# A change to a kernel

A Trainium2 kernel in raw Bass. Each change is traced through the code before it is run; then its result is given, and at the end why.

## The inputs

From the reference program:

~~~python
D_MODEL = 1024
BATCH = 1
SEQ = 512
DEPTH = 2
N_META = 16
HG_HEADS = 8
HG_KDIM = 128
HG_VDIM = 128
HG_WIDTH = HG_HEADS * HG_VDIM
HG_QK_WIDTH = HG_HEADS * HG_KDIM
CHUNK = 16
AT_HEADS = 8
AT_HEAD_DIM = 64
AT_WIDTH = AT_HEADS * 2 * AT_HEAD_DIM
MIX_WIDTH = HG_WIDTH + AT_WIDTH
Q_BLOCK = 128
ROPE_THETA = 10000.0
NORM_EPS = 1e-6
F_FLOOR = 1e-30
IN_COLS = (HG_QK_WIDTH, HG_QK_WIDTH, HG_QK_WIDTH, HG_WIDTH, HG_WIDTH,
           AT_WIDTH, AT_WIDTH, AT_WIDTH, AT_WIDTH)
IN_WIDTH = 9216
kernel_name = "hymba_hgrn2_diffattn_encoder"
_drawn_inputs = setup_inputs
def setup_inputs(seed: int = 0) -> dict:
    key = jax.random.key(seed)
    ks = jax.random.split(key, 10)
    f32 = jnp.float32
    return {
        "x": jax.random.normal(ks[0], (BATCH, SEQ, D_MODEL), f32),
        "meta_tokens": jax.random.normal(ks[1], (N_META, D_MODEL), f32),
        "norm_g": 1.0 + 0.02 * jax.random.normal(ks[2], (DEPTH, D_MODEL), f32),
        "w_in": jax.random.normal(ks[3], (DEPTH, D_MODEL, IN_WIDTH), f32) * D_MODEL ** -0.5,
        "hg_lb_logits": jax.random.normal(ks[4], (DEPTH, 2, HG_QK_WIDTH), f32),
        "hg_norm_g": 1.0 + 0.02 * jax.random.normal(ks[5], (DEPTH, HG_VDIM), f32),
        "diff_lambda": 0.1 * jax.random.normal(ks[6], (DEPTH, 4, AT_HEAD_DIM), f32),
        "diff_subln_g": 1.0 + 0.02 * jax.random.normal(ks[7], (DEPTH, 2 * AT_HEAD_DIM), f32),
        "w_out": jax.random.normal(ks[8], (DEPTH, MIX_WIDTH, D_MODEL), f32) * MIX_WIDTH ** -0.5,
        "final_norm_g": 1.0 + 0.02 * jax.random.normal(ks[9], (D_MODEL,), f32),
    }
def setup_inputs(seed=0):
    import zlib
    import numpy as np
    out = dict(_drawn_inputs(seed))
    spreads = {}
    factors = {'hg_norm_g': 4.737, 'diff_subln_g': 6.23, 'final_norm_g': 2.855}
    for name, (base, spread) in spreads.items():
        noise = np.random.default_rng([zlib.crc32(name.encode()), seed]).standard_normal(out[name].shape)
        drawn = base * np.exp(spread * noise) if base else spread * noise
        out[name] = jnp.asarray(drawn.astype(out[name].dtype))
    for name, factor in factors.items():
        out[name] = (out[name] * factor).astype(out[name].dtype)
    return out
~~~

## The kernel

This version passes the check below. Parts that the changes do not touch are left out, as marked.

~~~python
import math
from contextlib import ExitStack
import concourse.bass as bass
import numpy as np
from concourse import mybir
P = 128
DEPTH = 2
D_MODEL = 1024
N_META = 16
SEQ = 512
T = N_META + SEQ
HALF = T // 2
HG_HEADS = 8
AT_HEADS = 8
AT_HEAD_DIM = 64
HEADS = HG_HEADS + AT_HEADS
KT = D_MODEL // P
IN_TILES = 9216 // P
OUT_TILES = D_MODEL // P
NORM_EPS = 1e-6
F_FLOOR = 1e-30
ROPE_THETA = 10000.0
N_CHUNKS = SEQ // P
LEVELS = 8
META_LEVELS = 5
HG_TILES = ("zf", "zb", "q", "v", "g")
AT_TILES = ("aq", "ak", "av", "ag")
LAST = DEPTH - 1
SCALED = ("zf", "zb", "q", "v", "g", "av", "ag")
REAL_ONLY = ("q", "g", "aq", "ag", "outA", "outB", "outC")
STAGE_USE = {"zf": 0, "zb": 1, "g": 2, "aq": 0, "ak": 1, "ag": 2}
TOTALS_AT = {}
# ... lines 33 to 36 left out
TOTALS = _at
EARLY_TILES = 4
EARLY_K = KT - 1
def layer_units():
    units = []
    for c in range(HEADS):
        units += [(what, c, i, c - 1) for i, what in enumerate(HG_TILES if c < HG_HEADS else AT_TILES)]
        if c == HG_HEADS + 1:
            units += [("outA", c, j, c - 1) for j in range(OUT_TILES)]
    units += [("outB", HEADS, j, HEADS - 1) for j in range(EARLY_TILES)]
    units += [("outB", HEADS, j, HEADS) for j in range(EARLY_TILES, EARLY_TILES + 2)]
    units += [("outC", HEADS, 0, HEADS)]
    return units + [("outB", HEADS, j, HEADS) for j in range(EARLY_TILES + 2, OUT_TILES)]
UNITS = layer_units()
LAYER_UNITS = len(UNITS)
FIRST_UNIT = {c: next(i for i, u in enumerate(UNITS) if u[1] == c and u[0] != "outA") for c in range(HEADS)}
OUT_A_END = max(i for i, u in enumerate(UNITS) if u[0] == "outA") + 1
OUT_B = UNITS.index(("outB", HEADS, 0, HEADS - 1))
OUT_LATE = OUT_B + EARLY_TILES
OUT_C = OUT_LATE + 2
TILE_ORDER = (EARLY_TILES, EARLY_TILES + 1, *range(EARLY_TILES), *range(EARLY_TILES + 2, OUT_TILES))
CUT_AFTER = {OUT_C: range(EARLY_TILES + 2), OUT_C + 1: (EARLY_TILES + 2,), OUT_C + 2: (EARLY_TILES + 3,)}
TURN_KEYS = LEVELS + 1
HG_STEPS = LEVELS + 5
KF, KB, QB, QF = range(4)
TURNS = LEVELS - 1
READY = LEVELS + 1
AT_STEPS = 2 * 6 + 1
HG_FEED = (2, 3, 3, 3, 3, 3, 4, 4, 3, 3, 3, 4, 2)
AT_FEED = (3, 3, 3, 2, 2, 3, 2, 3, 2, 3, 2, 2, 2)
LAST_FEED = (3, 3, 3, 3, 2, 2, 2, 2, 2, 2, 2, 1, 1)
STACK_AFTER = {FIRST_UNIT[c] + (12 if c == HG_HEADS + 1 else 6): c - HG_HEADS for c in range(HG_HEADS, HEADS)}
def steps_of(c):
    return HG_STEPS if c < HG_HEADS else AT_STEPS
def mix_step(c):
    return HG_STEPS - 2 if c < HG_HEADS else 2 if c == HG_HEADS else 3
def stack_steps(l, c):
    last = 2 * query_chunks(l) - 1
    return (LEVELS, TURN_KEYS + 1) if c < HG_HEADS else (last, last + 1)
def low_steps(l, c):
    last = 2 * query_chunks(l) - 1
    return (TURN_KEYS + 1, TURN_KEYS + 2) if c < HG_HEADS else (last + 1, last + 1)
def share_fed(c, s):
    shares = HG_FEED if c < HG_HEADS else AT_FEED if c < HEADS - 1 else LAST_FEED
    return sum(shares[:s + 1]) / sum(shares)
def fed_units(c):
    fed = [i for i, u in enumerate(UNITS) if u[3] == c]
    return fed[0], fed[-1] + 1
def pieces_per_unit(c):
    return EARLY_K if c == HEADS - 1 else KT
def fed_pieces(c):
    first, end = fed_units(c)
    pieces = [(i, k) for i in range(first, end) for k in range(pieces_per_unit(c))]
    if c == HEADS - 1:
        late = EARLY_K - 1
        two_units = [p for p in pieces if p[0] < first + 2]
        pieces = [p for p in two_units if p[1] < late] + [p for p in two_units if p[1] == late] + \
            pieces[len(two_units):]
    return pieces
def pieces_by(c, s):
    if s < 0:
        return 0
    first, last = fed_units(c)
    pieces = (last - first) * pieces_per_unit(c)
    return round(share_fed(c, s) * pieces)
def units_after(c, s):
    earlier, now = pieces_by(c, s - 2), pieces_by(c, s - 1)
    last = {i: at for at, (i, _) in enumerate(fed_pieces(c))}
    return [i for i, at in last.items() if earlier <= at < now]
def unit_of(tile):
    return next(i for i, u in enumerate(UNITS) if u[0] == "outB" and u[2] == tile)
def short(l, what):
    return l == LAST and what in REAL_ONLY
def query_chunks(l):
    return N_CHUNKS + (l < LAST)
def before(a, full, per):
    return full * min(a, LAST * per) + (full - 1) * max(a - LAST * per, 0)
def turned(n):
    return before(n, 2, HEADS)
def gated_by(l, what, c):
    at = l * (3 * HG_HEADS + AT_HEADS)
    if what == "ag":
        return at + 3 * HG_HEADS + c - HG_HEADS + 1
    return at + 3 * c + STAGE_USE[what] + 1
def units_left(c):
    return units_after(c, steps_of(c)) if c >= 0 else ()
def landed():
    steps = {}
    for c in range(HEADS):
        for s in range(steps_of(c) + 1):
            for i in units_after(c, s):
                steps[i] = HG_STEPS * c + s
    return steps
LANDED = landed()
def raised():
    steps, taken = {}, set()
    for i, at in sorted(LANDED.items()):
        while at in taken:
            at += 1
        steps[i] = at
        taken.add(at)
    return steps
RAISED = raised()
def late_by(c, s, steps):
    return [i for i in LANDED if LANDED[i] + steps.get(UNITS[i][0], steps["any"]) == HG_STEPS * c + s]
def units_taken(c, s):
    return late_by(c, s, {"av": 0 if c == HG_HEADS else 1, "any": 0})
def units_gated(c, s):
    return [i for i in late_by(c, s, {"any": 1}) if UNITS[i][0] in ("zf", "zb", "g", "ag")]
def units_raised(c, s):
    return [i for i in RAISED if RAISED[i] == HG_STEPS * c + s]
def units_cut(c, s):
    return [i for i in RAISED if RAISED[i] + 1 == HG_STEPS * c + s]
def units_followed(c, s):
    wide = c == HG_HEADS
    return late_by(c, s, {"ak": 2 if wide else 1, "ag": 2 if wide else 3, "outA": 0, "outB": 0, "any": 2})
def split_turn(c, i):
    return c == HG_HEADS or c > HG_HEADS + 1 and UNITS[i][0] == "ak"
def turns_finished(c, s):
    return [i for i in units_followed(c, s - 1) if UNITS[i][0] in ("aq", "ak") and split_turn(c + 1, i)]
def encoder_trunk(nc, x_t, w_units, norm_g, lb_logits, hg_gain, lambdas, at_gain, final_g,
                  level_masks, identity, rope, out_t):
# ... lines 159 to 161 left out
    ALU = mybir.AluOpType
    ACT = mybir.ActivationFunctionType
    X = mybir.AxisListType.X
    N_RAW = 2
    N_CUT = 3
    ctx = ExitStack()
    with ctx:
        def sb(name, shape, dt=f32):
            return ctx.enter_context(nc.sbuf_tensor(name, shape, dt))
        def sem(name):
            return ctx.enter_context(nc.semaphore(name))
# ... lines 173 to 192 left out
        lam = sb("lam", [P, DEPTH])
        stage = sb("stage", [P, 2, 2, T])
        gate_f = sb("gate_f", [P, 3, T])
        totals = sb("totals", [P, 2, TOTALS])
# ... lines 197 to 220 left out
        minus_half = sb("minus_half", [P, N_CHUNKS + 1])
        mixed_t = sb("mixed_t", [P, T])
        sq = mixed_t
        rms_inv = sb("rms_inv", [P, T])
        eps_count = sb("eps_count", [P, 1])
        warm = sb("warm", [P, 1])
        neg_max = sb("neg_max", [P, 2, 2])
        row_sum = sb("row_sum", [P, 2, 2])
        row_inv = sb("row_inv", [P, 2, 2])
        proj = [ctx.enter_context(nc.psum_tensor(f"proj{i}", [P, 2, 512], f32)) for i in range(2)]
        pair = ctx.enter_context(nc.psum_tensor("pair", [P, 2, 512], f32))
        main = ctx.enter_context(nc.psum_tensor("main", [P, 512], f32))
        meta = ctx.enter_context(nc.psum_tensor("meta", [P, 512], f32))
        consts_in = sem("consts_in")
        masks_in = sem("masks_in")
        tables_in = sem("tables_in")
        x_in = [sem(f"x_in{k}") for k in range(KT)]
        gain_in = sem("gain_in")
        raw_in = [sem(f"raw_in{i}") for i in range(N_RAW)]
        out_stored = sem("out_stored")
        ones_set = sem("ones_set")
        pads_set = sem("pads_set")
        hi_cut = sem("hi_cut")
        lo_cut = sem("lo_cut")
        unit_done = sem("unit_done")
        evacuated = [sem(f"evacuated{i}") for i in range(2)]
        stage_read = sem("stage_read")
        qk_ready = sem("qk_ready")
        k_widened = sem("k_widened")
        k_copied = sem("k_copied")
        q_copied = sem("q_copied")
        level_done = sem("level_done")
        level_read = sem("level_read")
        meta_read = sem("meta_read")
        v_turned = sem("v_turned")
        v_ready = sem("v_ready")
        k_turned = sem("k_turned")
        k_ready = sem("k_ready")
        kv_done = sem("kv_done")
        states_ready = sem("states_ready")
        o_done = sem("o_done")
        sq_ready = sem("sq_ready")
        o_taken = sem("o_taken")
        o_inv_ready = sem("o_inv_ready")
        o_scaled = sem("o_scaled")
        o_turned = sem("o_turned")
        pool_step = sem("pool_step")
        root_ready = sem("root_ready")
        mixed = sem("mixed")
        mix_hi_ready = sem("mix_hi_ready")
        mix_lo_ready = sem("mix_lo_ready")
        s_done = sem("s_done")
        max_ready = sem("max_ready")
        exp_done = sem("exp_done")
        p_ready = sem("p_ready")
# ... lines 276 to 298 left out
        def tile_order(l):
            return TILE_ORDER if l > 0 else tuple(range(KT))
        def wait_tile(eng, n, k):
            tile = tile_order(n)[k]
            if n == 0:
                eng.wait_ge(x_in[tile], 16)
            elif tile < EARLY_TILES - 1:
                eng.wait_ge(last_added, (n - 1) * (EARLY_TILES - 1) + tile + 1)
            else:
                t = (n - 1) * LAYER_UNITS + (OUT_C if tile == EARLY_TILES - 1 else unit_of(tile))
                eng.wait_ge(evacuated[t % 2], evac_count(t))
        halves = (slice(0, HALF), slice(HALF, T))
        comps = (slice(0, AT_HEAD_DIM), slice(AT_HEAD_DIM, P))
        both = slice(0, HALF)
        def chunk(c):
            return slice(N_META + c * P, N_META + (c + 1) * P)
        def evac_count(t):
            return t // 2 + 1
        def last_out(l, j):
            return pair if j % 2 == 0 else proj[(l * LAYER_UNITS + OUT_C) % 2]
        def squares(j):
            return slice((j % N_CHUNKS) * P, (j % N_CHUNKS + 1) * P)
        def two(ap):
            return ap.rearrange("p (h n) -> p h n", h=2)
        def block_half(x, m, half):
            first = 0 if m < N_META else N_META
            return x[:, :, first:T].rearrange("p a (b h m) -> p a b h m", h=2, m=m)[:, :, :, half, :]
        def block_totals(a, m, half):
            n = (T if m <= N_META else SEQ) // m
            skip = 1 if m == N_META else 0
            src = gate_f[:, a, 0:T] if m == 1 else \
                totals[:, a, TOTALS_AT[m] + skip:TOTALS_AT[m] + n]
            return src.rearrange("p a (b h) -> p a b h", h=2)[:, :, :, half]
        def grown(l, what, bank):
            return bank[:, 0, 0:SEQ] if short(l, what) else bank[:, :, both]
        def rows_of(l, what, x):
            return x[:, N_META:T] if short(l, what) else two(x)
        def tokens(l, what):
            return slice(N_META if short(l, what) else 0, T)
        def normed(n):
            return slice(N_META if n == DEPTH else 0, T)
        def normed_halves(n):
            return ((0, slice(0, SEQ), normed(n)),) if n == DEPTH else \
                tuple((b, both, keys) for b, keys in enumerate(halves))
        def u_out(k):
            if k < 4:
                return decay[:, k, N_META:T]
            return ops[:, 0, k - 4, N_META:T]
        def halves_of(c, first, m, cols_at, n):
            at = ops[:, c % 2, first, cols_at:cols_at + n]
            return bass.AP(tensor=at.tensor, offset=at.offset,
                           ap=[[8 * T, P], [2 * m, n // (2 * m)], [T + m, 2], [1, m]])
        def moved_halves(c, first, m):
            at = 0 if m < N_META else N_META
            whole = halves_of(c, first, m, at, T - at)
            part, blocks, half, one = whole.ap
            return bass.AP(tensor=whole.tensor, offset=whole.offset, ap=[part, half, blocks, one])
        def facing_totals(m, first):
            at = gate_f[:, :, 0:T] if m == 1 else totals[:, :, TOTALS_AT[m]:TOTALS]
            skip = 1 if m == N_META else 0
            n_pairs = (T if m < N_META else SEQ) // (2 * m)
            across = at.ap[1][0]
            start, stride = (skip + 1, across - 1) if first == KF else (across + skip + 1, -across - 1)
            return bass.AP(tensor=at.tensor, offset=at.offset + start,
                           ap=[at.ap[0], [stride, 2], [2, n_pairs], [0, m]])
        block = ctx.enter_context(nc.Block())
        @block.sync
        def _(sp):
            def stack_other(a):
                sp.wait_ge(stack_lo, 4 * a + 2)
                for comp, rows in enumerate(comps):
                    sp.dma_start(q_stack[comps[1 - comp], comp, :].bitcast(f32), gate_f[rows, 2, :])\
                        .then_inc(stacked, 16)
                sp.wait_ge(stack_hi, 4 * (a + 1))
                for comp, rows in enumerate(comps):
                    sp.dma_start(k_stack[comps[1 - comp], comp, :].bitcast(f32),
                                 k_stack[rows, comp, :].bitcast(f32)).then_inc(stacked, 16)
            sp.dma_start(g_in[:, :, :], norm_g).then_inc(gain_in, 16)
            sp.dma_start(h[:, 0, :], x_t[:, 0, :]).then_inc(x_in[0], 16)
            for u in range(DEPTH * LAYER_UNITS):
                if u == 1:
                    for k in range(1, KT):
                        sp.dma_start(h[:, k, :], x_t[:, k, :]).then_inc(x_in[k], 16)
                if u == N_RAW:
                    for dst, src in ((ident[:, :], identity), (lb[:, :, :], lb_logits), (g_hg[:, :], hg_gain),
                                     (g_at[:, :], at_gain), (g_final[:, :], final_g),
                                     (lam_in[:, :, :, :], lambdas)):
                        sp.dma_start(dst, src).then_inc(consts_in, 16)
                if u == N_RAW + 1:
                    sp.dma_start(masks[:, :, :], level_masks).then_inc(masks_in, 16)
                    sp.dma_start(cos_sin[:, :, :], rope).then_inc(tables_in, 16)
                if u == LAYER_UNITS:
                    sp.wait_ge(stage_read, 3 * HEADS)
                    sp.dma_start(cos_sin[:, :, :], rope).then_inc(tables_in, 16)
                if u >= N_RAW:
                    sp.wait_ge(lo_cut, u - N_RAW + 1)
                sp.dma_start(w_raw[:, u % N_RAW, :, :], w_units[u]).then_inc(raw_in[u % N_RAW], 16)
                if u % LAYER_UNITS in STACK_AFTER:
                    stack_other(u // LAYER_UNITS * AT_HEADS + STACK_AFTER[u % LAYER_UNITS])
            for k in range(KT):
                sp.wait_ge(out_ready, k + 1)
                sp.dma_start(out_t[k], u_out(k)).then_inc(out_stored, 16)
            sp.wait_ge(out_stored, 16 * KT)
        @block.gpsimd
        def _(pool):
            pool.memset(ones[:, :], 1.0).then_inc(ones_set, 1)
            pool.memset(eps_count[:, :], D_MODEL * NORM_EPS).then_inc(ones_set, 1)
            pool.memset(o_sums[:, :], 0.0).then_inc(ones_set, 1)
            pool.memset(minus_half[:, :], -0.5).then_inc(ones_set, 1)
            pool.memset(v_meta[:, :], 0.0).then_inc(pads_set, 1)
            pool.memset(score_meta[:, :], 0.0).then_inc(pads_set, 1)
            pool.memset(cols[:, 7, :], 0.0).then_inc(pads_set, 1)
            pool.memset(o_rows[:, N_CHUNKS, :], 0.0).then_inc(pads_set, 1)
            pool.memset(k_low[:, :, :].bitcast(f32), 0.0).then_inc(pads_set, 1)
            def invert_rms(n):
                pool.wait_ge(sq_ready, n + 1)
                if n > 0:
                    pool.wait_ge(o_scaled, n)
                pool.tensor_scalar(o_inv[:, :], o_sums[:, :], P * NORM_EPS, None, ALU.add)\
                    .then_inc(pool_step, 1)
                pool.wait_ge(pool_step, n + 1)
                pool.tensor_tensor(o_inv[:, :], o_inv[:, :], minus_half[:, :], ALU.pow)\
                    .then_inc(o_inv_ready, 1)
            def cut_mixed(n):
                pool.wait_ge(mix_hi_ready, n + 1)
                ts = tokens(n // HEADS, "outA")
                pool.tensor_tensor(mix_lo[:, n % 8, ts], mixed_t[:, ts],
                                   mix_hi[:, n % 8, ts].bitcast(f32), ALU.subtract)\
                    .then_inc(mix_lo_ready, 1)
# ... lines 428 to 435 left out
        def _(act):
            own = [0]
            first_squares = [0]
            def step(ins):
                own[0] += 1
                ins.then_inc(act_step, 1)
                return own[0]
            def cut_high(u):
                act.wait_ge(raw_in[u % N_RAW], 16 * (u // N_RAW + 1))
                if u >= N_CUT:
                    act.wait_ge(unit_done, u - N_CUT + 1)
                act.activation(w_hi[:, u % N_CUT, :, :], w_raw[:, u % N_RAW, :, :], ACT.Copy)\
                    .then_inc(hi_cut, 1)
            def square_h(n, k):
                wait_tile(act, n, k)
                if k >= 4:
                    act.wait_ge(h_sq_added, n * (KT - 2) + max(k - 4, 1))
                act.activation(decay[:, k % 4, normed(n)], h[:, tile_order(n)[k], normed(n)], ACT.Square)\
                    .then_inc(h_sq, 1)
            def cut_u_high(l, k):
                tile = tile_order(l)[k]
                if k == 0 and l > 0:
                    act.wait_ge(unit_done, (l - 1) * LAYER_UNITS + OUT_B)
                if k == 0 and l == 0:
                    act.wait_ge(dve_step, 1)
                wait_tile(act, l, k)
                act.activation(u_hi[:, tile, :], h[:, tile, :], ACT.Copy, scale=g_in[:, l, tile:tile + 1])\
                    .then_inc(u_hi_ready, 1)
            def root(n):
                act.wait_ge(h_sq_summed, n + 1)
                if n == DEPTH:
                    act.activation(rms_inv[:, normed(n)], pair[:, 0, 0:SEQ], ACT.Sqrt, bias=eps_count[:, :])\
                        .then_inc(root_ready, 1)
                else:
                    act.activation(two(rms_inv[:, :]), pair[:, :, both], ACT.Sqrt, bias=eps_count[:, :])\
                        .then_inc(root_ready, 1)
            def load_root_table():
                step(act.activation(warm[:, :], eps_count[:, :], ACT.Sqrt))
            def raise_next(t):
                if t + N_CUT < DEPTH * LAYER_UNITS:
                    cut_high(t + N_CUT)
            def evacuate(l, i):
                what, c, j, _ = UNITS[i]
                t = l * LAYER_UNITS + i
                if what in ("aq", "ak"):
                    use = (l * HEADS + c) * 3 + STAGE_USE[what]
                    act.wait_ge(unit_done, t + 1)
                    if use >= 2:
                        act.wait_ge(stage_read, use - 1)
                    act.activation(rows_of(l, what, stage[:, use % 2, 0, :]), grown(l, what, proj[t % 2]), ACT.Copy,
                                   scale=AT_HEAD_DIM ** -0.5 if what == "aq" else 1.0)\
                        .then_inc(evacuated[t % 2], 1)
            def gate(l, i):
                what, c, _, _ = UNITS[i]
                t = l * LAYER_UNITS + i
                use = (l * HEADS + c) * 3 + STAGE_USE[what]
                a, b = (stage[:, use % 2, x, tokens(l, what)] for x in range(2))
                if what in ("zf", "zb"):
                    d = 0 if what == "zf" else 1
                    row = d * HG_HEADS + c
                    act.wait_ge(evacuated[t % 2], evac_count(t))
                    w = step(act.activation(b, a, ACT.Sigmoid, scale=-1.0))
                    act.activation(a, a, ACT.Sigmoid).then_inc(gated, 1)
# ... lines 499 to 501 left out
                    act.activation(ops[:, c % 2, (KF, KB)[d], :], b, ACT.Copy,
                                   scale=one_minus_lb[:, l, row:row + 1]).then_inc(k_scaled, 1)
                elif what in ("g", "ag"):
                    act.wait_ge(evacuated[t % 2], evac_count(t))
                    if what == "g":
                        act.activation(a, b, ACT.Sigmoid).then_inc(gated, 1)
                    else:
                        act.activation(a, b, ACT.Tanh, scale=0.5).then_inc(gated, 1)
            def copy_v(n):
                act.wait_ge(v_turned, n + 1)
                step(act.activation(v_main[:, :, :], main[:, :].rearrange("p (c n) -> p c n", c=4), ACT.Copy))
                act.activation(v_meta[0:N_META, :], meta[0:N_META, 0:P], ACT.Copy).then_inc(v_ready, 1)
            def scale_output(n):
                act.wait_ge(o_inv_ready, n + 1)
                chunks = query_chunks(n // HEADS)
                for j in range(chunks):
                    rows = P if j < N_CHUNKS else N_META
                    ins = act.activation(o_rows[0:rows, j, :], o_rows[0:rows, j, :], ACT.Copy,
                                         scale=o_inv[0:rows, j:j + 1])
                    if j < chunks - 1:
                        step(ins)
                    else:
                        ins.then_inc(o_scaled, 1)
            def copy_diagonal(g):
                act.wait_ge(level_done, g * LEVELS + 1)
                act.activation(score[:, :, :], pair[:, 0, :].rearrange("p (c n) -> p c n", c=N_CHUNKS),
                               ACT.Copy).then_inc(level_read, 1)
            def copy_keys(g, c, lv):
                if lv > 1:
                    act.wait_ge(k_widened, g * TURNS + lv - 1)
                else:
                    act.wait_ge(k_scaled, 2 * (g + 1))
                if lv > 2:
                    act.wait_ge(level_done, g * LEVELS + lv - 1)
                m = 2 ** (lv - 1)
                first = 0 if m < N_META else N_META
                dst = k_level[:, lv % 2, first:T].rearrange("p (b h m) -> p b h m", h=2, m=m)
                act.activation(dst, halves_of(c, KF, m, first, T - first), ACT.Copy).then_inc(k_copied, 1)
            def copy_queries(g, c, lv):
                act.wait_ge(qk_ready, g * READY + lv + 1)
                if lv > 2:
                    act.wait_ge(level_done, g * LEVELS + lv - 1)
                m = 2 ** (lv - 1)
                first = 0 if m < N_META else N_META
                dst = q_level[:, lv % 2, first:T].rearrange("p (b h m) -> p b h m", h=2, m=m)
                act.activation(dst, halves_of(c, QB, m, first, T - first), ACT.Copy).then_inc(q_copied, 1)
# ... lines 548 to 590 left out
            def copy_turned(a, j, chunks_before):
                rows = P if j < 4 else N_META
                act.wait_ge(p_turned, chunks_before + j + 1)
                step(act.activation(cols[:, 0:4, 0:rows],
                                    main[:, :].rearrange("p (c n) -> p c n", c=4)[:, :, 0:rows],
                                    ACT.Copy))
                act.activation(cols[0:N_META, 4, 0:rows], meta[0:N_META, 0:rows], ACT.Copy)\
                    .then_inc(pt_ready, 1)
            def attend(l, c, s):
# ... lines 600 to 614 left out
                if comp == 0 and 2 <= i < 2 + chunks:
# ... lines 616 to 624 left out
                    if j < chunks - 1:
                        act.wait_ge(pv_read, before(a, 4, AT_HEADS) + j + 1)
                    else:
                        act.wait_ge(o_taken, n + 1)
# ... lines 629 to 638 left out
            def stack_high(l, c, i):
                act.wait_ge(stage_read, 3 * (l * HEADS + c) + i + 1)
                for comp, rows in enumerate(comps):
                    act.activation((q_stack, k_stack)[i][rows, comp, :], gate_f[rows, i, :], ACT.Copy)\
                        .then_inc(stack_hi, 1)
            def round_mixed(l, c):
                n = l * HEADS + c
                if c >= HG_HEADS:
                    act.wait_ge(unit_done, l * LAYER_UNITS + OUT_A_END)
                act.wait_ge(mixed, n + 1)
                ts = tokens(l, "outA")
                act.activation(mix_hi[:, c % 8, ts], mixed_t[:, ts], ACT.Copy).then_inc(mix_hi_ready, 1)
# ... lines 651 to 703 left out
        def _(dve):
            own = [0]
            def step(ins):
                own[0] += 1
                ins.then_inc(dve_step, 1)
                return own[0]
            def after(w):
                dve.wait_ge(dve_step, w)
            made = {}
            def prepare_exponents():
                dve.wait_ge(consts_in, 16 * 6)
                w = step(dve.tensor_tensor(lb_work[:, 2, :], lb[:, 0, :], lb[:, 1, :], ALU.max))
                after(w)
                step(dve.tensor_tensor(lb_work[:, 0, :], lb[:, 0, :], lb_work[:, 2, :], ALU.subtract))
                dve.tensor_tensor(lb_work[:, 1, :], lb[:, 1, :], lb_work[:, 2, :], ALU.subtract)\
                    .then_inc(lb_max, 1)
                w = step(dve.tensor_tensor(lam_prod[:, :, :], lam_in[:, :, 0, :], lam_in[:, :, 1, :],
                                           ALU.mult))
                after(w)
                dve.tensor_reduce(lam_sum[:, :, :].rearrange("p a b -> p (a b)"), lam_prod[:, :, :],
                                  axis=X, op=ALU.add).then_inc(lb_max, 1)
            def prepare_lower_bounds():
# ... lines 726 to 736 left out
                w = step(dve.tensor_tensor(lb[:, 1, :], lb_work[:, 2, :], lb_work[:, 0, :], ALU.subtract))
                after(w)
                dve.tensor_scalar(one_minus_lb[:, :, :], lb[:, :, :], -1.0, 1.0, ALU.mult, ALU.add)\
                    .then_inc(bounds_ready, 1)
                dve.wait_ge(bounds_ready, 1)
                dve.wait_ge(lb_exp, 2)
                for l in range(DEPTH):
                    init = 0.8 - 0.6 * math.exp(-0.3 * l)
                    w = step(dve.tensor_tensor(lam[:, l:l + 1], lam_sum[:, l, 0:1], lam_sum[:, l, 1:2],
                                               ALU.subtract))
                    after(w)
                    step(dve.tensor_scalar(lam[:, l:l + 1], lam[:, l:l + 1], -1.0, -init, ALU.mult, ALU.add))
                    step(dve.tensor_scalar(g_at[:, l:l + 1], g_at[:, l:l + 1],
                                           math.sqrt(P) * (1.0 - init) * 0.5, None, ALU.mult))
                step(dve.tensor_scalar(g_hg[:, :], g_hg[:, :], math.sqrt(P), None, ALU.mult))
                w = step(dve.tensor_scalar(g_final[:, :], g_final[:, :], math.sqrt(D_MODEL), None, ALU.mult))
                after(w)
            def cut_low(u):
                dve.wait_ge(hi_cut, u + 1)
                dve.tensor_tensor(w_lo[:, u % N_CUT, :, :], w_raw[:, u % N_RAW, :, :],
                                  w_hi[:, u % N_CUT, :, :].bitcast(f32), ALU.subtract).then_inc(lo_cut, 1)
            def cut_after(l, units):
                for i in units:
                    if l * LAYER_UNITS + i + N_CUT < DEPTH * LAYER_UNITS:
                        cut_low(l * LAYER_UNITS + i + N_CUT)
            def add_squares(n, k):
                dve.wait_ge(h_sq, n * KT + k + 1)
                if k > 1:
                    dve.wait_ge(h_sq_added, n * (KT - 2) + k - 1)
                ts = normed(n)
                dve.tensor_tensor(sq[:, ts], decay[:, 0, ts] if k == 1 else sq[:, ts], decay[:, k % 4, ts],
                                  ALU.add).then_inc(h_sq_added, 1)
            def invert_roots(n):
                dve.wait_ge(root_ready, n + 1)
                after(step(dve.reciprocal(rms_inv[:, normed(n)], rms_inv[:, normed(n)])))
            def cut_u_low(l, k):
                tile = tile_order(l)[k]
                wait_tile(dve, l, k)
                dve.wait_ge(u_hi_ready, l * KT + k + 1)
                dve.scalar_tensor_tensor(u_lo[:, tile, :], h[:, tile, :], g_in[:, l, tile:tile + 1],
                                         u_hi[:, tile, :].bitcast(f32), ALU.mult, ALU.subtract)\
                    .then_inc(u_lo_ready, 1)
            def scale_tables(l):
                dve.wait_ge(tables_in, 16 * (l + 1))
                dve.tensor_tensor(cos_sin[:, :, :], cos_sin[:, :, :],
                                  rms_inv[:, :].unsqueeze(1).to_broadcast([P, 2, T]), ALU.mult)\
                    .then_inc(tables_scaled, 1)
                dve.wait_ge(tables_scaled, l + 1)
            def evacuate(l, i):
                what, c, _, _ = UNITS[i]
                if what not in SCALED:
                    return
                t = l * LAYER_UNITS + i
                g = l * HG_HEADS + c
                dve.wait_ge(unit_done, t + 1)
                use = (l * HEADS + c) * 3 + STAGE_USE.get(what, 0)
                if what in ("zf", "zb", "g", "ag") and use >= 2:
                    dve.wait_ge(stage_read, use - 1)
                if what in ("zf", "zb", "g"):
                    if 2 * g + (what == "g") > 0:
                        dve.wait_ge(k_scaled, 2 * g + (what == "g"))
                    dst = stage[:, use % 2, 1 if what == "g" else 0, :]
                elif what == "ag":
                    dst = stage[:, use % 2, 1, :]
                elif what == "q":
                    if g > 0:
# ... lines 803 to 809 left out
                dve.tensor_tensor(rows_of(l, what, dst), grown(l, what, proj[t % 2]), rows_of(l, what, rms_inv),
                                  ALU.mult).then_inc(evacuated[t % 2], 1)
            def norm_out():
                invert_roots(DEPTH)
                for k in range(KT):
                    dve.scalar_tensor_tensor(u_out(k), h[:, k, N_META:T], g_final[:, k:k + 1],
                                             rms_inv[:, N_META:T], ALU.mult, ALU.mult).then_inc(out_ready, 1)
            def follow(l, i):
                what, c, j, _ = UNITS[i]
                t = l * LAYER_UNITS + i
                n = l * HEADS + c
                if what in ("outA", "outB"):
                    dve.wait_ge(unit_done, t + 1)
                    sums = rows_of(l, what, h[:, j, :])
                    dve.tensor_tensor(sums, sums, grown(l, what, proj[t % 2]), ALU.add)\
                        .then_inc(evacuated[t % 2], 1)
                    return
                if what in ("q", "v", "av"):
                    return
                if what == "outC":
                    for tile in range(EARLY_TILES):
                        first = l * LAYER_UNITS + unit_of(tile)
                        dve.wait_ge(evacuated[first % 2], evac_count(first))
                        if tile < EARLY_TILES - 1:
                            dve.wait_ge(last_done, l * (EARLY_TILES - 1) + tile + 1)
# ... lines 835 to 837 left out
                        dve.tensor_tensor(sums, sums, grown(l, what, last_out(l, tile)), ALU.add)\
                            .then_inc(last_added if tile < EARLY_TILES - 1 else evacuated[t % 2], 1)
                        add_squares(l + 1, TILE_ORDER.index(tile) - 1)
                    return
                use = n * 3 + STAGE_USE[what]
                if what in ("aq", "ak"):
                    dve.wait_ge(evacuated[t % 2], evac_count(t))
                else:
                    dve.wait_ge(gated, gated_by(l, what, c))
                if use:
                    dve.wait_ge(stage_read, use)
                ts = tokens(l, what)
                a, b = stage[:, use % 2, 0, ts], stage[:, use % 2, 1, ts]
                if what in ("zf", "zb"):
                    d = 0 if what == "zf" else 1
                    row = d * HG_HEADS + c
                    oml = one_minus_lb[:, l, row:row + 1]
                    w = step(dve.tensor_scalar(a, a, oml, lb[:, l, row:row + 1], ALU.mult, ALU.add))
                    after(w)
                    dve.tensor_scalar(gate_f[:, d, :], a, F_FLOOR, None, ALU.max)\
                        .then_inc(stage_read, 1)
                elif what == "g":
                    dve.tensor_tensor(gates[:, c % 2, ts], a, b, ALU.mult).then_inc(stage_read, 1)
                elif what == "ag":
                    dve.scalar_tensor_tensor(gates[:, c % 2, ts], a, 1.0, b, ALU.add, ALU.mult)\
                        .then_inc(stage_read, 1)
                else:
                    made["swapped"] = step(dve.stream_shuffle(b, a, [r ^ 1 for r in range(32)]))
                    after(made["swapped"])
                    step(dve.tensor_tensor(a, a, cos_sin[:, 0, ts], ALU.mult))
                    if not split_turn(c, i):
                        finish_turn(l, i)
            def finish_turn(l, i):
                what, c, _, _ = UNITS[i]
                use = (l * HEADS + c) * 3 + STAGE_USE[what]
                ts = tokens(l, what)
                a, b = stage[:, use % 2, 0, ts], stage[:, use % 2, 1, ts]
                after(made["swapped"])
                w = step(dve.tensor_tensor(b, b, cos_sin[:, 1, ts], ALU.mult))
                after(w)
                if c > HG_HEADS:
                    dve.wait_ge(stack_lo, 4 * (l * AT_HEADS + c - HG_HEADS))
                dve.tensor_tensor(gate_f[:, 0 if what == "aq" else 1, ts], a, b, ALU.add).then_inc(stage_read, 1)
            def stack_low(a, i):
                for comp, rows in enumerate(comps):
                    dve.wait_ge(stack_hi, 4 * a + 2 * i + comp + 1)
                    low = gate_f[rows, 2, :] if i == 0 else k_low[rows, comp, :]
                    dve.tensor_tensor(low, gate_f[rows, i, :],
                                      (q_stack, k_stack)[i][rows, comp, :].bitcast(f32),
                                      ALU.subtract).then_inc(stack_lo, 1)
            def copy_level(g, lv):
                dve.wait_ge(level_done, g * LEVELS + lv + 1)
                src = pair[:, lv % 2, :].rearrange("p (c n) -> p c n", c=N_CHUNKS)
                dve.wait_ge(level_read, g * LEVELS + lv)
                if g == 0:
                    dve.wait_ge(masks_in, 16)
                mask = masks[:, lv - 1, :].unsqueeze(1).to_broadcast([P, N_CHUNKS, P])
                dve.copy_predicated(score[:, :, :], mask, src).then_inc(level_read, 1)
            def copy_meta_levels(g):
                dve.wait_ge(level_done, g * LEVELS + META_LEVELS)
                w = step(dve.tensor_copy(score_meta[0:N_META, 0:N_META], meta[0:N_META, 0:N_META]))
                for lv in range(1, META_LEVELS):
                    after(w)
                    ins = dve.copy_predicated(score_meta[0:N_META, 0:N_META], masks[0:N_META, lv - 1, 0:N_META],
                                              meta[0:N_META, lv * N_META:(lv + 1) * N_META])
                    if lv < META_LEVELS - 1:
                        w = step(ins)
                    else:
                        ins.then_inc(meta_read, 1)
            def total_pairs(lv):
                m = 2 ** (lv - 1)
                first = 0 if m < N_META else N_META
                n_pairs = (T - first) // (2 * m)
                out_at = TOTALS_AT[2 * m]
                if lv > 1:
                    after(made["totals"])
                made["totals"] = step(dve.tensor_tensor(
                    totals[:, :, out_at:out_at + n_pairs],
                    block_totals(slice(0, 2), m, 0), block_totals(slice(0, 2), m, 1), ALU.mult))
            def start_operands(l, c):
                g = l * HG_HEADS + c
                dve.wait_ge(k_scaled, 2 * (g + 1))
                dve.tensor_tensor(k_sum, ops[:, c % 2, KF, :], ops[:, c % 2, KB, :], ALU.add)\
                    .then_inc(qk_ready, 1)
                t = l * LAYER_UNITS + FIRST_UNIT[c] + 2
                dve.wait_ge(evacuated[t % 2], evac_count(t))
                dve.wait_ge(stage_read, 3 * (l * HEADS + c) + 2)
                step(dve.tensor_tensor(ops[:, c % 2, QB, :], q_raw, gate_f[:, 1, :], ALU.mult))
                dve.tensor_tensor(ops[:, c % 2, QF, :], q_raw, gate_f[:, 0, :], ALU.mult)\
                    .then_inc(qk_ready, 1)
            def widen_keys(g, c, lv):
                m = 2 ** (lv - 1)
                dve.wait_ge(k_copied, g * TURNS + lv)
                if lv > 1:
                    dve.wait_ge(k_widened, g * TURNS + lv - 1)
                    after(made["totals"])
                else:
                    dve.wait_ge(qk_ready, g * READY + 1)
                keys = moved_halves(c, KF, m)
                dve.tensor_tensor(keys, keys, facing_totals(m, KF), ALU.mult).then_inc(k_widened, 1)
            def widen_queries(g, c, lv):
                m = 2 ** (lv - 1)
                dve.wait_ge(qk_ready, g * READY + lv + 1)
                dve.wait_ge(q_copied, g * TURNS + lv)
                queries = moved_halves(c, QB, m)
                dve.tensor_tensor(queries, queries, facing_totals(m, QB), ALU.mult).then_inc(qk_ready, 1)
            def chain_back(g):
                dve.wait_ge(kv_done, 2 * g + 1)
                if g > 0:
                    dve.wait_ge(o_done, g)
                w = step(dve.tensor_copy(state_b[:, 3, :], pair[:, 0, 3 * P:4 * P]))
                at = TOTALS_AT[P]
                for j in (2, 1, 0):
                    after(w)
                    w = step(dve.scalar_tensor_tensor(state_b[:, j, :], state_b[:, j + 1, :],
                                                      totals[:, 1, at + j:at + j + 1],
                                                      pair[:, 0, j * P:(j + 1) * P], ALU.mult, ALU.add))
            def chain_forward(g):
# ... lines 956 to 958 left out
                for j in range(3):
                    after(w)
                    ins = dve.scalar_tensor_tensor(state_f[:, j + 1, :], state_f[:, j, :],
                                                   totals[:, 0, at + j:at + j + 1],
# ... lines 963 to 967 left out
            def scale_output(n):
                dve.wait_ge(o_inv_ready, n + 1)
                rows = o_rows[:, 0:N_CHUNKS, :]
                ins = dve.tensor_tensor(rows, rows, o_inv[:, 0:N_CHUNKS].unsqueeze(2)
                                        .to_broadcast([P, N_CHUNKS, P]), ALU.mult)
                if n // HEADS < LAST:
                    step(ins)
                    rows = o_rows[0:N_META, N_CHUNKS, :]
                    ins = dve.tensor_scalar(rows, rows, o_inv[0:N_META, N_CHUNKS:N_CHUNKS + 1], None, ALU.mult)
                ins.then_inc(o_scaled, 1)
# ... lines 978 to 990 left out
            def gate_meta(l, c):
                if l == LAST:
                    return
                gain = g_hg[:, l:l + 1] if c < HG_HEADS else g_at[:, l:l + 1]
                dve.wait_ge(o_turned, turned(l * HEADS + c) + 2)
                dve.scalar_tensor_tensor(mixed_t[:, 0:N_META], meta[:, 0:N_META], gain,
                                         gates[:, c % 2, 0:N_META], ALU.mult, ALU.mult).then_inc(mixed, 1)
# ... lines 998 to 1026 left out
            def row_max(a, i, comp):
                rows = P if i < 4 else N_META
                dve.wait_ge(s_done, 2 * before(a, 5, AT_HEADS) + 2 * i + comp + 1)
                dve.tensor_reduce(neg_max[0:rows, i % 2, comp:comp + 1], pair[0:rows, :, both],
                                  axis=mybir.AxisListType.XY, op=ALU.max, negate=True)\
                    .then_inc(max_ready, 1)
# ... lines 1033 to 1123 left out
        def _(pe):
            def piece(l, i, k):
                what, c, j, _ = UNITS[i]
                t = l * LAYER_UNITS + i
                if k == 0:
                    pe.wait_ge(lo_cut, t + 1)
                    if t >= 2:
                        pe.wait_ge(evacuated[t % 2], evac_count(t - 2))
                    if what == "outA":
                        pe.wait_ge(mix_lo_ready, l * HEADS + HG_HEADS)
# ... lines 1134 to 1149 left out
            def last_piece(l, tile):
# ... lines 1151 to 1153 left out
                elif tile == 1:
                    pe.wait_ge(evacuated[t % 2], evac_count(t - 2))
                else:
                    pe.wait_ge(last_added, l * (EARLY_TILES - 1) + tile - 1)
# ... lines 1158 to 1164 left out
            def feed(l, c, s):
                for i, k in fed_pieces(c)[pieces_by(c, s - 1):pieces_by(c, s)]:
                    piece(l, i, k)
            def sum_squares(n):
                if n == 0:
                    pe.wait_ge(ones_set, 4)
                pe.wait_ge(h_sq_added, (n + 1) * (KT - 2))
                for b, cols_out, cols_n in normed_halves(n):
                    pe.matmul(pair[:, b, cols_out], ones[:, :], sq[:, cols_n], start=True, stop=False)
                pe.wait_ge(h_sq, (n + 1) * KT)
                for b, cols_out, cols_n in normed_halves(n):
                    ins = pe.matmul(pair[:, b, cols_out], ones[:, :], decay[:, (KT - 1) % 4, cols_n],
                                    start=False, stop=True)
                ins.then_inc(h_sq_summed, 1)
            def turn_v(l, c):
                if l == 0 and c == 0:
                    pe.wait_ge(consts_in, 16 * 6)
                t = l * LAYER_UNITS + FIRST_UNIT[c] + (3 if c < HG_HEADS else 2)
                pe.wait_ge(evacuated[t % 2], evac_count(t))
                if l * HEADS + c > 0:
                    pe.wait_ge(o_taken, l * HEADS + c)
                for j in range(N_CHUNKS):
                    pe.transpose(main[:, j * P:(j + 1) * P], v_t[:, chunk(j)], ident[:, :])
                pe.transpose(meta[0:N_META, 0:P], v_t[:, 0:N_META], ident[:, :]).then_inc(v_turned, 1)
# ... lines 1189 to 1196 left out
                def operands(at, n):
                    if lv == 0:
                        return k_sum[:, at:at + n], q_raw[:, at:at + n]
                    return k_level[:, lv % 2, at:at + n], q_level[:, lv % 2, at:at + n]
# ... lines 1201 to 1207 left out
            def turn_main(n):
                pe.wait_ge(o_scaled, n + 1)
                for j in range(N_CHUNKS):
                    ins = pe.transpose(main[:, j * P:(j + 1) * P], o_rows[:, j, :], ident[:, :])
                ins.then_inc(o_turned, 1)
            def turn_meta(n):
                if n // HEADS == LAST:
                    return
                pe.transpose(meta[:, 0:P], o_rows[:, N_CHUNKS, :], ident[:, :])\
                    .then_inc(o_turned, 1)
# ... lines 1218 to 1278 left out
            def attend(l, c, s):
# ... lines 1280 to 1312 left out
                if comp == 1 and 1 <= i < 1 + chunks:
# ... lines 1314 to 1317 left out
                    else:
                        pe.wait_ge(pv_read, before(a, 4, AT_HEADS) + j)
                    pe.wait_ge(p_ready, chunks_before + j + 1)
                    p = qk_dec[0:rows, j % 2, 0, :]
# ... lines 1322 to 1363 left out
        for i, (what, c, j, _) in enumerate(UNITS):
# ... lines 1365 to 1385 left out
    row = np.arange(P)
# ... lines 1387 to 1389 left out
    return masks, np.eye(P, dtype=np.float32), rope
def kernel(x, meta_tokens, norm_g, w_in, hg_lb_logits, hg_norm_g, diff_lambda, diff_subln_g,
# ... lines 1392 to 1397 left out
    tokens = np.concatenate([meta_tokens, x[0]], axis=0)
# ... lines 1399 to 1415 left out
    args = [nc.dram_tensor(k, v.shape, mybir.dt.from_np(v.dtype), kind="ExternalInput").ap()
            for k, v in arrays.items()]
    out = nc.dram_tensor("out_t", (KT, P, SEQ), mybir.dt.float32, kind="ExternalOutput").ap()
# ... lines 1419 to 1422 left out
~~~

## The check

Each version is built for the chip and then run in the instruction-level simulator with its race detector on. The run must end, and the outputs must be finite and agree with the reference within bounds. A version can fail by a data race, a semaphore race, a deadlock, NaN or inf, wrong values, a read of memory that it has not written, or a refusal by the build. The simulator fills memory that was never written with NaN and refuses most reads of bytes that still belong to an earlier tile.

## Change 1, to the kernel above

~~~diff
--- before.py
+++ after.py
@@ -66,6 +66,10 @@
 AT_FEED = (3, 3, 3, 2, 2, 3, 2, 3, 2, 3, 2, 2, 2)
 LAST_FEED = (3, 3, 3, 3, 2, 2, 2, 2, 2, 2, 2, 1, 1)
 STACK_AFTER = {FIRST_UNIT[c] + (12 if c == HG_HEADS + 1 else 6): c - HG_HEADS for c in range(HG_HEADS, HEADS)}
+SWAP_AFTER = {i + 4: i for i, u in enumerate(UNITS) if u[0] in ("aq", "ak")}
+def swaps_by(t):
+    l, i = divmod(t, LAYER_UNITS)
+    return (l + 1) * sum(x <= i for x in SWAP_AFTER.values()) + l * sum(x > i for x in SWAP_AFTER.values())
 def steps_of(c):
     return HG_STEPS if c < HG_HEADS else AT_STEPS
 def mix_step(c):
@@ -245,6 +249,7 @@
         unit_done = sem("unit_done")
         evacuated = [sem(f"evacuated{i}") for i in range(2)]
         stage_read = sem("stage_read")
+        swapped = sem("swapped")
         qk_ready = sem("qk_ready")
         k_widened = sem("k_widened")
         k_copied = sem("k_copied")
@@ -373,6 +378,14 @@
                 for comp, rows in enumerate(comps):
                     sp.dma_start(k_stack[comps[1 - comp], comp, :].bitcast(f32),
                                  k_stack[rows, comp, :].bitcast(f32)).then_inc(stacked, 16)
+            def swap_rows(l, i):
+                what, c, _, _ = UNITS[i]
+                t = l * LAYER_UNITS + i
+                use = (l * HEADS + c) * 3 + STAGE_USE[what]
+                a, b = (stage[:, use % 2, x, tokens(l, what)] for x in range(2))
+                sp.wait_ge(evacuated[t % 2], evac_count(t))
+                for row in range(2):
+                    sp.dma_start(b[row:P:2, :], a[1 - row:P:2, :]).then_inc(swapped, 16)
             sp.dma_start(g_in[:, :, :], norm_g).then_inc(gain_in, 16)
             sp.dma_start(h[:, 0, :], x_t[:, 0, :]).then_inc(x_in[0], 16)
             for u in range(DEPTH * LAYER_UNITS):
@@ -393,6 +406,8 @@
                 if u >= N_RAW:
                     sp.wait_ge(lo_cut, u - N_RAW + 1)
                 sp.dma_start(w_raw[:, u % N_RAW, :, :], w_units[u]).then_inc(raw_in[u % N_RAW], 16)
+                if u % LAYER_UNITS in SWAP_AFTER:
+                    swap_rows(u // LAYER_UNITS, SWAP_AFTER[u % LAYER_UNITS])
                 if u % LAYER_UNITS in STACK_AFTER:
                     stack_other(u // LAYER_UNITS * AT_HEADS + STACK_AFTER[u % LAYER_UNITS])
             for k in range(KT):
@@ -862,8 +877,7 @@
                     dve.scalar_tensor_tensor(gates[:, c % 2, ts], a, 1.0, b, ALU.add, ALU.mult)\
                         .then_inc(stage_read, 1)
                 else:
-                    made["swapped"] = step(dve.stream_shuffle(b, a, [r ^ 1 for r in range(32)]))
-                    after(made["swapped"])
+                    dve.wait_ge(swapped, 16 * 2 * swaps_by(t))
                     step(dve.tensor_tensor(a, a, cos_sin[:, 0, ts], ALU.mult))
                     if not split_turn(c, i):
                         finish_turn(l, i)
@@ -872,7 +886,6 @@
                 use = (l * HEADS + c) * 3 + STAGE_USE[what]
                 ts = tokens(l, what)
                 a, b = stage[:, use % 2, 0, ts], stage[:, use % 2, 1, ts]
-                after(made["swapped"])
                 w = step(dve.tensor_tensor(b, b, cos_sin[:, 1, ts], ALU.mult))
                 after(w)
                 if c > HG_HEADS:
~~~

### Trace

1. The hunks in order.
- Constants: `SWAP_AFTER` maps unit `i + 4` to `i` for every aq and ak unit. `swaps_by(t)` counts the swaps up to and including unit `t`.
- One new semaphore, `swapped`.
- `swap_rows` on SP: waits on `evacuated`, then issues two DMAs from `stage[..., 0, ...]` to `stage[..., 1, ...]`, 64 rows each, each adding 16 to `swapped`.
- The SP loop calls it after the load of unit `u`, before `stack_other`.
- `follow` on DVE: the `stream_shuffle` and its `after` go; a wait `swapped >= 32 * swaps_by(t)` comes.
- `finish_turn`: its `after(made["swapped"])` goes.

2. Indices. Heads 0 to 7 hold units 0..39. Head 8 has aq 40, ak 41, av 42, ag 43. Head 9 has 44..47, then outA is 48..55. Head 10 starts at 56, head 15 at 76, outB at 80, and `LAYER_UNITS` is 89. So `SWAP_AFTER` is 44→40, 45→41, 48→44, 49→45, 60→56, 61→57, ..., 80→76, 81→77. All keys lie below 89, so no swap is lost.
`swaps_by(40)` is 1, `swaps_by(41)` is 2, `swaps_by(77)` is 16. For layer 1, unit 40: 2*1 + 1*15 = 17. The totals match 32 per swap.

3. Does the SP wait close a cycle? Swap of x follows the load of u = x + 4, which needs `lo_cut >= x + 3`, so `cut_low(x + 2)`, made at step `RAISED[x - 1] + 1`.
- Head 8, fed in c = 7: cumulative pieces are 2, 4, 6, 9, 11, 14, 17, 20, 22, 25, 27, 30, 32, so 40..43 land at 95, 98, 101, 104. Unit 39 lands at 91. Follow of 40 is at 97 and its cut at 92; follow of 41 is at 99 and its cut at 96.
- Head 9, fed in c = 8 with 96 pieces (9, 18, 27, 33, ...): 44..47 land at 105..108. Follow of 44 is at 107, cut at 105; follow of 45 is at 108, cut at 106.
- Head 10: 56, 57 land at 120, 123; follows at 122, 124, cuts at 118, 121. Heads 11 to 15 repeat that spacing.
The cut always lies in an earlier step than the wait.

4. Does ACT wait on SP in turn? SP cannot load x + 5 before `evacuated` for x. `cut_high(x + 5)` is `raise_next(x + 2)`, at `RAISED[x + 2]`, later than the evacuation at `LANDED[x]`, since `RAISED` strictly rises. `evacuate` of x needs `stage_read >= use - 1`, which older follows give. `stack_other` comes at 46, 56, 62, ..., 82, after both swaps of its head (45, 49, 61, ..., 81). No deadlock is found in the printed order.

5. Are the new operands in order? `b[row:P:2, :]` names partitions row, row+2, ..., 64 of them, the source the opposite parity: the same permutation as `r ^ 1`. Partitions are in dim 0, and an SBUF to SBUF DMA may move them. The one-row step rule in the Trainium skill is for compute engines; for a DMA step of two rows it does not name a refusal. Both sides use `tokens(l, what)`, so 528 columns or 512 in layer 1, all evacuated by ACT. No destination row repeats.

6. Can the DMA's bytes clash with a neighbour? Row `b` of slot `use % 2` was last touched by use - 2; the evacuation waits for that `stage_read`, and SP waits on the evacuation. DVE overwrites `a` only after `swapped`. That is enough provided the wait really means this unit's two DMAs have landed.

7. Does the wait mean that? For unit 44 DVE waits `swapped >= 96` (third swap). Increments come from swaps 40 and 41 (64 together), then 32 from swap 44. Can swap 45 be issued before swap 44 has finished? SP does not wait on `swapped` anywhere. After swap 44 it needs, for u = 49, `lo_cut >= 48`, meaning `cut_low(47)`, which DVE makes at step 106 (unit 44 raised at 105). Then swap 45 waits for `evacuated` of 45: ACT needs `unit_done >= 46` and, with use 28, `stage_read >= 27`. That last is ag 43 (use 26), followed on DVE at 104 + 2 = 106. The DVE wait for swap 44 stands at 107. So nothing printed that lets swap 45 go comes after DVE's wait at 107. The middle of `piece` and of `attend` is left out; the printed part of `piece` for unit 45 waits only `lo_cut` and the evacuation of 43.

8. What then meets 96? Four DMAs feed the count: two of swap 44, two of swap 45, each as increments from separate engines. For example 16 from the first DMA of 44, 8 from its second and 8 from the first of 45 give 64 + 32 = 96 while half of the second is still missing. The Trainium skill's DMA page says that completion is not FIFO per issuing engine, and that two DMAs in flight sharing one semaphore can let a wait pass before the earlier one has landed. SP issue order therefore closes nothing.

9. Is the older pair alike? Units 40 and 41: swap 41 needs `cut_low(43)` at 96 and evacuation of 41 at 98, while DVE waits for 40 at 97. The evacuation waits for `stage_read >= 24`, all uses before aq 40, so aq 40's turn is not a condition. Step labels alone do not order ACT's 98 after DVE's 97, though left-out level code might. The pair 44 and 45 stands without that doubt. The loads use separate `raw_in[u % N_RAW]` and `x_in[k]`, which avoid such sharing; `consts_in` is waited only at its total.

10. The removed `after` in `finish_turn`: the swap was `made["swapped"]`; now the wait in `follow` precedes `finish_turn` on DVE. The product on `a` is still covered by `after(w)` with a later step. This part is sound, given a valid wait.

11. Weighing. Deadlock, layout, counts and stage reuse close. What remains is `swapped` shared by two swaps of a head that may be in flight together, with a wait at an intermediate count. The forecast is that the race detector reports this semaphore wait as one that different increments can meet; a stale read of `b` would be its consequence.

Verdict before the run: it fails with a semaphore race (chance of passing: 12 in 100).

### Result

The version failed with a semaphore race.

~~~text
SemaphoreRace: DVE (I-5385) waits for semaphore $123 swapped >= 96, which can be met by SP (I-178) (incremented it to 80), SP (I-179) (incremented it to 96) and also by SP (I-183) (incremented it to 112), SP (I-184) (incremented it to 128): on hardware the wait may pass after either.
~~~

## Trying a fix

Steps 7 and 8 found it: DVE's wait for 96 belongs to unit 44, SP's I-178 and I-179 (80, 96) to its swap, I-183 and I-184 (112, 128) to unit 45's. The aq and ak swaps need separate semaphores, which keeps SP unblocked.

~~~diff
--- before.py
+++ after.py
@@ -68,7 +68,6 @@
 STACK_AFTER = {FIRST_UNIT[c] + (12 if c == HG_HEADS + 1 else 6): c - HG_HEADS for c in range(HG_HEADS, HEADS)}
 SWAP_AFTER = {i + 4: i for i, u in enumerate(UNITS) if u[0] in ("aq", "ak")}
-def swaps_by(t):
-    l, i = divmod(t, LAYER_UNITS)
-    return (l + 1) * sum(x <= i for x in SWAP_AFTER.values()) + l * sum(x > i for x in SWAP_AFTER.values())
+def swaps_by(l, c):
+    return l * AT_HEADS + c - HG_HEADS + 1
 def steps_of(c):
     return HG_STEPS if c < HG_HEADS else AT_STEPS
@@ -250,5 +249,5 @@
         evacuated = [sem(f"evacuated{i}") for i in range(2)]
         stage_read = sem("stage_read")
-        swapped = sem("swapped")
+        swapped = [sem(f"swapped{i}") for i in range(2)]
         qk_ready = sem("qk_ready")
         k_widened = sem("k_widened")
@@ -386,5 +385,5 @@
                 sp.wait_ge(evacuated[t % 2], evac_count(t))
                 for row in range(2):
-                    sp.dma_start(b[row:P:2, :], a[1 - row:P:2, :]).then_inc(swapped, 16)
+                    sp.dma_start(b[row:P:2, :], a[1 - row:P:2, :]).then_inc(swapped[STAGE_USE[what]], 16)
             sp.dma_start(g_in[:, :, :], norm_g).then_inc(gain_in, 16)
             sp.dma_start(h[:, 0, :], x_t[:, 0, :]).then_inc(x_in[0], 16)
@@ -878,5 +877,5 @@
                         .then_inc(stage_read, 1)
                 else:
-                    dve.wait_ge(swapped, 16 * 2 * swaps_by(t))
+                    dve.wait_ge(swapped[STAGE_USE[what]], 16 * 2 * swaps_by(l, c))
                     step(dve.tensor_tensor(a, a, cos_sin[:, 0, ts], ALU.mult))
                     if not split_turn(c, i):
~~~

Each semaphore gains 32 per head, and DVE waits for the full total. The next head's swap of the same kind follows an evacuation that needs `stage_read >= use - 1`, which includes this head's turn and so comes after its wait. One more semaphore is used. The counts start at 32 and end at 512 in both. A hidden race on a stage row or a deadlock over SP in left-out code is the remaining risk, and looks modest. Chance of passing: 84 in 100.

The patched version passed the check.

The patched version passed, so the run confirms the split into two semaphores and its counts; it was not run on a chip. The patch cures the fault: the aq and ak swaps of a head may still be in flight together, and no wait was added. It gives up one further semaphore and nothing of the change. "need separate semaphores" is too strong: a wait on `swapped` in SP before the next swap would also separate the counts, but would hold SP.

## Why change 1 failed

The rule comes from the message and from the Trainium skill's DMA page: completion is not FIFO per issuing engine, and DMAs in flight that share a semaphore can let a wait pass early. On a chip DVE could read stale rows of `b`. Before the change the swap was a `stream_shuffle` on DVE itself, and `after(made["swapped"])` waited for it, so no DMA count was involved.

The trace in hindsight. The forecast was right, and by the true cause. Step 7 decided it, with step 8's split count.

Step 5 is false in "528 columns or 512 in layer 1": `REAL_ONLY` holds aq but not ak, so ak swaps 528 columns in both layers. The fault does not depend on it.

The result settles step 7's doubt about the left-out middle of `piece` and `attend`: nothing there orders the pair. Step 9's doubt about units 40 and 41 is settled too: left-out level code orders swap 41 after DVE's wait for 40. In the patched version they use different semaphores, so that order no longer matters.

To carry over. When several DMAs count on one semaphore and a wait takes a count short of the total, check that every increment which the wait does not count is ordered after the wait, or after all the increments that it counts. Here neither held: SP waited for no swap to land, and the gate of `use - 1` fell one use short of DVE's wait.
